# A change to a kernel

A Trainium2 kernel in raw Bass. Each change is traced through the code before it is run; then its result is given, and at the end why.

## The inputs

From the reference program:

~~~python
D_MODEL = 1024
BATCH = 1
SEQ = 512
DEPTH = 2
MEM_LEN = 256
EPS = 1e-6
Q_BLOCK = 128
A_HEADS = 8
A_QK_DIM = 64
A_V_DIM = 2 * A_QK_DIM
A_WIDTH = A_HEADS * A_V_DIM
B_WIDTH = D_MODEL // 2
CONV_W = 3
C_HEADS = 12
C_DIM = 128
C_WIDTH = C_HEADS * C_DIM
X_HEADS = 4
X_DIM = 128
X_WIDTH = X_HEADS * X_DIM
EVEN_MIX = A_WIDTH + B_WIDTH + X_WIDTH
ODD_MIX = C_WIDTH + X_WIDTH
EVEN_IN = 4 * A_WIDTH + 4 * B_WIDTH + 2 * X_WIDTH
ODD_IN = 4 * C_WIDTH + C_HEADS + 2 * X_WIDTH
CHUNK = 64
N_A_LAYERS = DEPTH // 2
N_B_LAYERS = DEPTH - N_A_LAYERS
SSM_GROUP = 16
N_GROUPS = D_MODEL // SSM_GROUP
SSM_STATE = 64
HEAD_DIM = 64
N_HEADS = D_MODEL // HEAD_DIM
D_FF = 2816
DT_MIN = 1e-3
DT_MAX = 1e-1
_drawn_inputs = setup_inputs
def setup_inputs(seed=0):
    out = dict(first_inputs(seed))
    for name, value in second_inputs(seed + 1).items():
        if name != "x":
            out[name + "_2"] = value
    return out
def setup_inputs(seed=0):
    import zlib
    import numpy as np
    out = dict(_drawn_inputs(seed))
    spreads = {}
    factors = {'e_norm_g': 2.681,
     'e_a_q_norm_g': 7.533,
     'e_a_k_norm_g': 7.351,
     'e_a_out_norm_g': 6.805,
     'e_b_conv_b': 8.0,
     'e_x_q_norm_g': 8.0,
     'e_x_k_norm_g': 8.0,
     'e_mem_norm_g': 8.0,
     'o_norm_g': 8.0,
     'o_c_q_norm_g': 8.0,
     'o_c_k_norm_g': 8.0,
     'o_x_q_norm_g': 8.0,
     'o_x_k_norm_g': 8.0,
     'o_mem_norm_g': 8.0,
     'a_norm_2': 56.072,
     'a_lam_re_2': 200.0,
     'kv_norm_2': 138.098,
     'k_norm_2': 200.0,
     'b_norm_2': 200.0,
     'b_q_norm_2': 200.0,
     'ffn_norm_2': 24.104,
     'ffn_conv_b_2': 35.752,
     'a_lam_im_2': 64.0,
     'a_b_re_2': 64.0,
     'a_b_im_2': 64.0,
     'a_c_re_2': 64.0,
     'a_c_im_2': 64.0,
     'a_log_dt_2': 64.0}
    for name, (base, spread) in spreads.items():
        noise = np.random.default_rng([zlib.crc32(name.encode()), seed]).standard_normal(out[name].shape)
        drawn = base * np.exp(spread * noise) if base else spread * noise
        out[name] = __import__('jax').numpy.asarray(drawn.astype(out[name].dtype))
    for name, factor in factors.items():
        out[name] = (out[name] * factor).astype(out[name].dtype)
    return out
~~~

## The kernel

This version passes the check below. Parts that the changes do not touch are left out, as marked.

~~~python
from contextlib import ExitStack
import concourse.bass as bass
from concourse import mybir
F32 = mybir.dt.float32
F32R = mybir.dt.float32r
I32 = mybir.dt.int32
ALU = mybir.AluOpType
ACT = mybir.ActivationFunctionType
AX_X = mybir.AxisListType.X
P = 128
SEQ, DM, MEM = 512, 1024, 256
TT = SEQ // P
KT = DM // P
DFF = 2816
EPS = 1e-6
BIG = -3.0e38
HL = 2
RAW = 2
LAM_INIT = 0.8 - 0.6 * 1.0
A_HEADS, C_HEADS, X_HEADS, SB_HEADS = 8, 12, 4, 16
# ... lines 21 to 27 stand in the diff
def down_order(kt, first=0):
    groups = down_groups(kt, first)
    return [(0, g) for g in groups] + [(1, g) for g in groups[-2:] + groups[:-2]]
def weight_units(w):
    units, gains = [], []
    def cols(mat, k0, kn, c):
        v = mat.rearrange("(k p) n -> p k n", p=P)
        half = kn // 2
# ... lines 36 to 73 left out
    for layer in range(2):
# ... lines 75 to 88 left out
class Stage:
    def __init__(self, kind, src=None, name=None, T=TT, n=0, h=None, y=None, kt=0, c=0, aux=None, kt_ready=None,
                 akind=None, heads=0, y0=0, operand=None, gate=None, us=None, prep=None, owed=None, ev=None,
                 wtype=None, nu=0, to=None, step=1, stage_at=0, hd=0, dst=0, layer=0, host=None, host_at=0, host_end=0, h_from=None,
                 tail=None, lead=None, mem=None, x=None, more=None, more_at=0, ahead=None, seven=None, rows=None):
        self.kind, self.src, self.name, self.T, self.n, self.h, self.y, self.kt = kind, src, name, T, n, h, y, kt
        self.c, self.aux, self.kt_ready, self.akind, self.heads, self.y0 = c, aux, kt_ready, akind, heads, y0
        self.operand, self.gate, self.us, self.prep, self.owed, self.ev = operand, gate, us, prep, owed, ev
        self.wtype, self.nu, self.to, self.step, self.stage_at = wtype, nu, to, step, stage_at
        self.hd, self.dst, self.layer = hd, dst, layer
        self.host, self.host_at, self.host_end, self.h_from = host, host_at, host_end, h_from
        self.tail, self.lead, self.mem, self.x = tail, lead, mem, x
        self.more, self.more_at, self.ahead, self.seven, self.rows = more, more_at, ahead, seven, rows
class Counts:
    def __init__(self):
        self.of, self.total, self.given = {}, {}, {}
    def mark(self, *key):
        assert key not in self.of, key
        self.total[key[0]] = self.total.get(key[0], 0) + 1
        self.of[key] = self.total[key[0]]
def build(nc, w, out, upto=None):
    units, unit_gain = weight_units(w)
    NU = len(units)
    with ExitStack() as ctx:
        def sb(name, shape, dt=F32):
            return ctx.enter_context(nc.sbuf_tensor(name, shape, dt))
        def sem(name):
            return ctx.enter_context(nc.semaphore(name))
        h = sb("h", [P, TT, DM])
        u_hi = sb("u_hi", [P, KT, SEQ], F32R)
        u_lo = sb("u_lo", [P, KT, SEQ], F32R)
        raw = sb("raw", [P, RAW, 4, 512])
        w_hi = sb("w_hi", [P, HL, 4, 512], F32R)
        w_lo = sb("w_lo", [P, HL, 4, 512], F32R)
        big = sb("big", [P, 22, SEQ])
# ... lines 124 to 129 left out
        att = sb("att", [P, 24, SEQ])
# ... lines 131 to 142 left out
        G = ctx.enter_context(nc.psum_tensor("G", [P, 4, 512], F32))
        X = ctx.enter_context(nc.psum_tensor("X", [P, 4, 512], F32))
# ... lines 145 to 175 left out
        for layer in range(2):
# ... lines 177 to 182 left out
        def gain(name, k=0):
            return par[:, at[name] + k:at[name] + k + 1]
# ... lines 185 to 202 left out
        mark = counts.mark
        plan = []
        freed = []
        gfreed = [[], [], [], []]
        state = dict(n=0, norm=0, chunk=0)
        tails, a_mixes = [], []
        def aux(*key, ready=True):
            freed.append(key)
            if ready:
                mark("aux_ready", len(freed) - 1)
            return len(freed) - 1
        def stage(kind, **fields):
            s = Stage(kind, **fields)
# ... lines 216 to 224 stand in the diff
                s.added = [("h_done", prev.i, 1, t) for t in range(TT)]
            else:
                s.cut, s.before = prev.dst, [("h_done", prev.i - 1, t) for t in range(TT)]
                s.added = [("h_done", prev.i, t) for t in range(TT)]
            for part in range(2):
                for t in range(TT):
                    mark("h_squared", s.i, part, t)
            for t in range(TT):
# ... lines 233 to 241 stand in the diff
            return s
        def plan_owed(q, m):
            q.aux = [] if m == 0 else q.aux
            q.aux.append(aux("operand", q.i, m))
# ... lines 246 to 290 left out
        def plan_chunks(items, hosts=(), owed=None):
# ... lines 292 to 446 left out
        def plan_down(kt, first=0, host=None, host_at=0, y=None):
# ... lines 448 to 454 left out
            G = len(s.groups)
# ... lines 456 to 473 left out
        def plan_seven(layer):
            s = Stage("seven", n=state["n"], c=state["chunk"], nu=2 * SEVEN, layer=layer, aux={})
            s.i = len(plan)
# ... lines 477 to 506 stand in the diff
            plan[-1].seven = s
# ... lines 508 to 704 left out
        seven = {s.n + u: s for s in plan if s.kind == "seven" for u in range(s.nu)}
        lo_pieces = [0 if n in seven else u[-1][1].stop for n, u in enumerate(units)]
        lo_before = [sum(lo_pieces[:n]) for n in range(NU + 1)]
        hi_pieces = [0 if n in seven else 1 if g is None else 4 for n, g in enumerate(unit_gain)]
        hi_before = [sum(hi_pieces[:n]) for n in range(NU + 1)]
        def at_(*key):
            return sems[key[0]], counts.of[key]
        def by(*key):
            given = counts.given.get(key[0], 0) + 1
            assert counts.of[key] == given, (key, counts.of[key], given)
            counts.given[key[0]] = given
            return sems[key[0]], 1
# ... lines 717 to 730 left out
        def product_at(s, j, p):
            return s.base + 7 * j + p + 1
        def ring(s, q):
            return (s.first + q // 2) % 2, slice(256 * (q % 2), 256 * (q % 2) + 256)
# ... lines 735 to 752 stand in the diff
        def gate_rows(j):
            return work[:, 2 + 2 * (j % 2):4 + 2 * (j % 2), :]
        def conv_rows(j):
            return att[:, 8 + 2 * (j % 2):10 + 2 * (j % 2), :]
        def value_rows_of(j):
            return big[:, 2 * (j + 1):2 * (j + 1) + 2, :]
        def two(b):
            return b.rearrange("p (a n) -> p a n", n=256)
        def chain_bank(j):
            return two(G[:, j % 2, :])
        by_row_pairs = [(0, 0), (0, 1), (1, 0), (1, 1), (0, 2), (0, 3), (1, 2), (1, 3)]
        def block_at(n, m):
            if n in rowwise:
                return bb[n] + (1, 2, 5, 6)[m]
# ... lines 767 to 778 stand in the diff
        h_loaded = sem("h_loaded")
        wc_loaded = sem("wc_loaded")
        mem_loaded = sem("mem_loaded")
        raw_loaded = [sem(f"raw_loaded{i}") for i in range(RAW)]
        w_hi_done = sem("w_hi_done")
        w_lo_done = sem("w_lo_done")
        blocks = sem("blocks")
        consts = sem("consts")
# ... lines 787 to 806 left out
        def link(name, eng, ins):
            chained[name] += 1
            ins.then_inc(chain[name], 1)
            eng.wait_ge(chain[name], chained[name])
# ... lines 811 to 835 left out
        def _(sp):
# ... lines 837 to 846 left out
            for k, (dst, src) in enumerate(loads[1:-1]):
                if k == 20 or k == 32:
                    n = 2 + k // 32
                    sp.wait_ge(w_hi_done, hi_before[n - 1])
                    sp.wait_ge(w_lo_done, lo_before[n - 1])
# ... lines 852 to 854 left out
                sp.dma_start(dst, src).then_inc(par_loaded, 16)
            def u_load(k):
# ... lines 857 to 862 stand in the diff
                    rows = dL.rearrange("(h t) g a n -> t h g a n", t=8)
                    for t in range(8):
                        for a in range(2):
                            sp.dma_start(rows[t][:, :, a, :],
# ... lines 867 to 888 left out
                for a in range(2):
                    if n == plan[sb_mix.values[a]].n + 5:
# ... lines 891 to 893 left out
                        sp.dma_start(row_before, dV[a, 0:SEQ].rearrange("(t p) n -> p t n", p=P))\
                          .then_inc(value_shifted, 16)
                if n == e_down.n + 2:
# ... lines 897 to 907 stand in the diff
                    unit_load(n)
                for lead, s in row_norms:
                    if n == lead:
# ... lines 911 to 914 left out
                        sp.dma_start(row_scale, w["ffn_norm"][s.rows].partition_broadcast(P)).then_inc(rows_loaded, 16)
# ... lines 916 to 931 left out
            rows = out.rearrange("(t p) n -> p t n", p=P)
# ... lines 933 to 938 left out
        def complex_mul(name, eng, V, dr, di, ar, ai, br, bi, t1, negate_im=False):
# ... lines 940 to 958 left out
        def _(pool):
            def do(ins):
                link("pool", pool, ins)
# ... lines 962 to 1055 left out
            def pool_s5_table():
                C, S, R = s5_Ct, s5_St, s5_Rt
# ... lines 1058 to 1093 left out
            def pool_o_rms(s, hd):
# ... lines 1095 to 1098 left out
                pool.wait_ge(*at_("o_summed", s.i, hd))
# ... lines 1100 to 1142 stand in the diff
                do(pool.tensor_scalar(qk_ss[:, 0:N], qk_ss[:, 0:N], q.hd * EPS, None, ALU.add))
# ... lines 1144 to 1166 left out
            for n in range(NUSED):
# ... lines 1168 to 1198 left out
                for last, s in tails:
# ... lines 1200 to 1214 stand in the diff
                kn = parts[-1][1].stop
                if unit_gain[n] is None:
                    if ks[0]:
                        return
                    nc.scalar.activation(w_hi[:, wb[n], 0:kn], raw[:, n % RAW, 0:kn], ACT.Copy).then_inc(w_hi_done, 1)
# ... lines 1220 to 1224 left out
            def stage_qk(s, m, lim):
                act.wait_ge(blocks, lim)
                scale = mem_rstd[:, m:m + 1] if s.ev == "memkv" else 1.0
# ... lines 1228 to 1236 left out
            def square_part(s, part, t):
# ... lines 1238 to 1240 left out
                nc.scalar.activation(junk[:, :, :].rearrange("p a b -> p (a b)")[:, c0:c1], h[:, t, c0:c1], ACT.Square,
                                     scale=DM ** -0.5, accum_out=ss[:, 4 * part + t:4 * part + t + 1]).then_inc(*by("h_squared", s.i, part, t))
# ... lines 1243 to 1274 left out
            def token_high(s, name):
                act.wait_ge(*at_("su_made", s.i, name))
                if name == "S1":
                    act.wait_ge(blocks, bb[s.n - 2] + 4)
                nc.scalar.activation(token_half(name)[0], token_sum(name), ACT.Copy)\
                    .then_inc(*by("su_high", s.i, name))
            def product_high(s, q):
                if q >= 7 * SEVEN:
# ... lines 1283 to 1293 stand in the diff
                    .then_inc(*by("sw_high", s.i, q))
# ... lines 1295 to 1300 stand in the diff
                    product_high(s, q + 3)
                    if q == 0:
                        token_high(s, "S3")
                    if p == 1:
                        act.wait_ge(blocks, product_at(s, j, 0))
# ... lines 1306 to 1325 stand in the diff
                        y_split(s.ahead, 0)
                    if j == SEVEN - 1 and p == 5:
                        w_high(s.n + s.nu)
                w_high(s.n + s.nu + 1)
            def owed_copy(q, m):
                dst = big_mk if q.ev == "memkv" else q.to[:, q.dst:q.dst + 4, :]
                act.wait_ge(*at_("aux_ready", q.aux[m]))
                nc.scalar.activation(dst[:, :, m * P:(m + 1) * P],
                                     X[:, q.aux[m] % 4, :].rearrange("p (a b) -> p a b", b=P), ACT.Copy,
                                     scale=gain(q.name)).then_inc(*by("operand", q.i, m))
# ... lines 1336 to 1529 left out
            for s in plan:
# ... lines 1531 to 1546 left out
                elif s.kind == "s5c":
                    for k in range(4):
                        c, half = k // 2, k % 2
# ... lines 1550 to 1565 left out
                        owed_copy(s.owed, m)
# ... lines 1567 to 1572 stand in the diff
                            act.wait_ge(s5_l_made, 16 * 16)
                            s5_load_zl(0)
                            s5_load_zl(1)
                        if s.ahead is not None and u == 1:
                            act.wait_ge(blocks, bb[n])
# ... lines 1578 to 1671 left out
                elif s.kind == "down":
                    if s.seven is None:
                        act.wait_ge(*at_(*s.y))
                    def y_high(l):
                        if not 0 <= l < len(s.loads):
                            return
                        if s.seven is not None:
                            act.wait_ge(*at_("s_y", s.seven.i, s.loads[l][-1] // 2 - 1))
                        act.wait_ge(blocks, bb[s.n + max(s.free_at[l] + 1, 0)])
# ... lines 1681 to 1684 left out
                        y_high(0)
# ... lines 1686 to 1691 stand in the diff
                        if s.tail is not None and p == len(s.groups):
# ... lines 1693 to 1713 left out
        def _(dve):
# ... lines 1715 to 1736 left out
            def w_low(n, ks=range(4)):
                if n >= NUSED or n in seven:
                    return
                for k in ks:
                    if k >= lo_pieces[n]:
                        continue
                    if unit_gain[n] is None:
                        dve.wait_ge(w_hi_done, hi_before[n] + 1)
                        V.tensor_tensor(w_lo[:, wb[n], k], raw[:, n % RAW, k], w_hi[:, wb[n], k].bitcast(F32),
                                        ALU.subtract).then_inc(w_lo_done, 1)
                    else:
                        name, k0 = unit_gain[n]
                        dve.wait_ge(w_hi_done, hi_before[n] + k + 1)
                        V.scalar_tensor_tensor(w_lo[:, wb[n], k], raw[:, n % RAW, k], gain(name, k0 + k),
                                               w_hi[:, wb[n], k].bitcast(F32), ALU.mult, ALU.subtract)\
                            .then_inc(w_lo_done, 1)
# ... lines 1753 to 1808 left out
            def conv(dst, src, cw, cb):
                link("dve", dve, V.tensor_scalar(dst, src, cw(2), cb, ALU.mult, ALU.add))
                link("dve", dve, V.scalar_tensor_tensor(dst[:, 1:SEQ], src[:, 0:SEQ - 1], cw(1), dst[:, 1:SEQ],
                                                        ALU.mult, ALU.add))
                return V.scalar_tensor_tensor(dst[:, 2:SEQ], src[:, 0:SEQ - 2], cw(0), dst[:, 2:SEQ],
                                              ALU.mult, ALU.add)
# ... lines 1815 to 1818 left out
            def product_low(s, q):
# ... lines 1820 to 1824 left out
                V.tensor_tensor(w_lo[:, r, :, c], weight_half(s, j, PRODUCTS[p][1]), w_hi[:, r, :, c].bitcast(F32),
# ... lines 1826 to 1872 stand in the diff
# ... lines 1873 to 1878 left out
                T = len(s.steps)
                maps = 2 if s.akind == "A" else 1
                if t < T:
                    hd, i = s.steps[t]
                    head = s.y0 + hd
                    L = MEM if s.akind == "X" else P * (i + 1)
# ... lines 1885 to 1909 left out
                if 1 <= t <= T:
                    i = s.steps[t - 1][1]
                    L = MEM if s.akind == "X" else P * (i + 1)
# ... lines 1913 to 2054 left out
            for s in plan:
# ... lines 2056 to 2061 left out
                elif s.kind == "chunk":
# ... lines 2063 to 2072 stand in the diff
                            if b != 6:
                                token_low(s.seven, {4: "S1", 5: "S2", 7: "S4"}[b])
                        if s.host is not None and s.host is not prep:
                            dve_slot(s.host, s.host_at + b)
                        if s.i == sb_mix.values[0] and b == 3:
                            V.memset(big[0:1, 20, :], 0.0).then_inc(*by("value_zero", sb_mix.i))
# ... lines 2079 to 2217 left out
        def _(pe):
            def bank(a):
                if a >= 4:
                    pe.wait_ge(*at_(*freed[a - 4]))
                return X[:, a % 4, :]
# ... lines 2223 to 2286 left out
            def pe_seven(s):
                for q in range(7 * SEVEN):
                    j, p = divmod(q, 7)
                    a, _ = PRODUCTS[p]
                    r, c = ring(s, q)
                    pe.wait_ge(*at_("sw_done", s.i, q))
# ... lines 2293 to 2317 stand in the diff
                    return
# ... lines 2319 to 2324 left out
                T = len(s.steps)
# ... lines 2326 to 2354 left out
                if 0 <= t - TURN < T:
# ... lines 2356 to 2358 left out
                    S = scores(s, t - TURN)
# ... lines 2360 to 2619 left out
    for name, value in inputs.items():
# ... lines 2621 to 2630 left out
~~~

## The check

Each version is built for the chip and then run in the instruction-level simulator with its race detector on. The run must end, and the outputs must be finite and agree with the reference within bounds. A version can fail by a data race, a semaphore race, a deadlock, NaN or inf, wrong values, a read of memory that it has not written, or a refusal by the build. The simulator fills memory that was never written with NaN and refuses most reads of bytes that still belong to an earlier tile.

## Change 1, to the kernel above

~~~diff
--- before.py
+++ after.py
@@ -21,7 +21,7 @@
 SB_TURN, SB_SUM = 3, 3
 TURN, VALUE, BACK = 3, 4, 7
 SEVEN = 10
-PRODUCTS = (("A11", "B11"), ("A12", "B21"), ("S1", "T1"), ("S2", "T2"), ("S4", "B22"), ("A22", "T4"), ("S3", "T3"))
+PRODUCTS = (("A11", "B11"), ("S1", "T1"), ("A12", "B21"), ("S2", "T2"), ("S4", "B22"), ("S3", "T3"), ("A22", "T4"))
 def down_groups(kt, first=0):
     groups = [range(k, min(k + 4, kt)) for k in range(0, kt, 4)]
     return groups[first:] + groups[:first]
@@ -216,9 +216,9 @@
             s.i = len(plan)
             plan.append(s)
             return s
-        def plan_tile_norm():
+        def plan_tile_norm(rows=None):
             prev = plan[-1]
-            s = Stage("tile_norm", T=TT, aux={})
+            s = Stage("tile_norm", T=TT, aux={}, rows=rows)
             s.i = ("tile_norm", prev.i)
             if prev.kind == "down":
                 s.cut, s.before = 512, [("h_done", prev.i, 0, t) for t in range(TT)]
@@ -233,9 +233,12 @@
                 mark("h_rms", s.i, t)
                 mark("xn_ready", s.i, t)
                 for b in range(2):
-                    s.aux[t, b] = aux("u_ready", s.i, t, b)
+                    kept = rows is not None and t >= 2
+                    s.aux[t, b] = aux("x_copied" if kept else "u_ready", s.i, t, b)
                     mark("u_hi_done", s.i, t, b)
                     mark("u_ready", s.i, t, b)
+                    if kept:
+                        mark("x_copied", s.i, t, b)
             prev.tail = state["lead"] = s
             tails.append((prev.n + prev.nu - 1, s))
             state["kt_ready"] = [("u_ready", s.i, TT - 1, k // 4) for k in range(KT)]
@@ -477,30 +480,37 @@
             plan[-1].seven = s
             s.norm = plan[-1].lead
             plan.append(s)
+            for name in ("A11", "A12"):
+                mark("joined", s.i, name)
             for name in ("S1", "S2", "S4", "S3"):
                 for sem_name in ("su_made", "su_high", "su_done"):
                     mark(sem_name, s.i, name)
             for j in range(SEVEN):
-                for name in ("T1", "T2", "T4", "T3"):
-                    mark("sw_made", s.i, j, name)
+                for name in ("T2", "T4"):
+                    mark("t_made", s.i, j, name)
                 for p in range(7):
                     mark("sw_high", s.i, 7 * j + p)
                     mark("sw_done", s.i, 7 * j + p)
-                s.aux[j] = aux("p4", s.i, j, ready=False)
-                for name in ("p1", "p5", "u2", "p4", "c11", "c12", "c21", "c22", "s_act", "s_y"):
+                s.aux[j] = aux("corner", s.i, j, "c21", ready=False)
+                for name in ("p1", "p5", "u2", "u3"):
+                    mark("part", s.i, j, name)
+                for name in ("c11", "c12", "c22", "c21"):
+                    mark("corner", s.i, j, name)
+                for name in ("s_act", "s_y"):
                     mark(name, s.i, j)
                 for m in range(2):
+                    mark("s_tap", s.i, j, m)
                     mark("s_conv", s.i, j, m)
-            gfreed[0].append(("c22", s.i, SEVEN - 2))
-            gfreed[1].append(("c22", s.i, SEVEN - 1))
-            gfreed[2].append(("c12", s.i, SEVEN - 1))
-            gfreed[3].append(("c11", s.i, SEVEN - 1))
+            gfreed[0].append(("corner", s.i, SEVEN - 2, "c22"))
+            gfreed[1].append(("corner", s.i, SEVEN - 1, "c22"))
+            gfreed[2].append(("corner", s.i, SEVEN - 1, "c12"))
+            gfreed[3].append(("corner", s.i, SEVEN - 1, "c11"))
             state["n"] += s.nu
             state["chunk"] += 1
             state["y"] = ("s_y", s.i, SEVEN - 1)
             return s
         def plan_ffn(layer):
-            plan_tile_norm().rows = layer
+            plan_tile_norm(layer)
             plan_chunks([("up", "T", dict(dst=0, layer=layer))])
             s = plan_seven(layer)
             plan_down(22).first_y = ("s_y", s.i, 0)
@@ -735,18 +745,36 @@
         A_HALF = {"A11": (slice(0, 4), slice(0, 256)), "A12": (slice(4, 8), slice(0, 256)),
                   "A22": (slice(4, 8), slice(256, 512)), "S1": (slice(0, 4), slice(256, 512))}
         SU = {"S2": 0, "S3": 1, "S4": 2}
-        RAW_HALF = {"B11": (0, 0), "B12": (0, 256), "B21": (1, 0), "B22": (1, 256)}
-        MADE = {"T1": 0, "T2": 1, "T3": 2, "T4": 3}
+        RAW_HALF = {"B11": (0, 0), "B21": (1, 0), "B22": (1, 256)}
         def token_half(name):
             if name in A_HALF:
                 k, c = A_HALF[name]
                 return u_hi[:, k, c], u_lo[:, k, c]
             return su_hi[:, SU[name]], su_lo[:, SU[name]]
+        def half_tile(o):
+            return att[:, o:o + 2, :].rearrange("p a (b n) -> p (a b) n", n=256)
+        def first_sum(j):
+            return half_tile(2 * (j % 2))
+        border_sum, long_sum = half_tile(4), half_tile(6)
         def weight_half(s, j, name):
-            if name in MADE:
-                return att[:, 2 * MADE[name]:2 * MADE[name] + 2, :].rearrange("p a (b n) -> p (a b) n", n=256)
+            if name == "T1":
+                return first_sum(j)
+            if name == "T3":
+                return border_sum
+            if name in ("T2", "T4"):
+                return long_sum
+            if name == "B21" and j % 2:
+                return raw[:, s.n % RAW, :, 256:512]
             u, c = RAW_HALF[name]
-            return raw[:, (s.n + 2 * j + u) % RAW, :, c:c + 256]
+            return raw[:, (s.n + u) % RAW, :, c:c + 256]
+        def quarter(s, j, name):
+            k, c = {"B11": (0, 1), "B12": (0, 0), "B21": (1, 1), "B22": (1, 0)}[name]
+            o = DFF * c + 256 * (j + 1)
+            return w["ffn_w_up"][s.layer][SEQ * k:SEQ * k + SEQ, o:o + 256].rearrange("(k p) n -> p k n", p=P)
+        sevens = [s for s in plan if s.kind == "seven"]
+        def x_copy(name):
+            k, c = (A_HALF | {"A21": A_HALF["S1"]})[name]
+            return big[:, 14:22, :][:, k, c]
         def token_sum(name):
             o = 6 + 2 * ("S1", "S2", "S3", "S4").index(name)
             return big[:, o:o + 2, :].rearrange("p a (b n) -> p (a b) n", n=256)
@@ -767,12 +795,37 @@
             if n - 1 in rowwise:
                 return bb[n - 1] + (3, 4, 7, 8)[m]
             return bb[n] + m + 1
+        def loaded_at(n):
+            return raw_loaded[n % RAW], 32 * (n // RAW + 1 - SEVEN * sum(s.n < n for s in sevens))
+        def first_at(s, j):
+            return 16 * (SEVEN // 2 * s.layer + j // 2 + 1)
+        def border_at(s, j):
+            return border_loaded, 16 * (SEVEN * s.layer + j + 1)
+        def b21_loaded(j):
+            return odd_b21_loaded if j % 2 else half_loaded["B21"]
+        def half_at(s, q):
+            j, p = divmod(q, 7)
+            name = PRODUCTS[p][1]
+            if name == "T1":
+                return first_summed[j % 2], first_at(s, j)
+            if name in ("T2", "T4"):
+                return at_("t_made", s.i, j, name)
+            if name == "T3":
+                return border_summed, 16 * (SEVEN * s.layer + j + 1)
+            if name == "B21":
+                return b21_loaded(j), first_at(s, j)
+            return half_loaded[name], 16 * (SEVEN * s.layer + j + 1)
         def unit_at(n):
             if n in seven:
                 s = seven[n]
                 return s.base + 7 * SEVEN - 2 * (s.n + s.nu - 1 - n)
             return block_at(n, 3)
         rows_loaded = sem("rows_loaded")
+        half_loaded = {name: sem(f"loaded_{name}") for name in RAW_HALF}
+        odd_b21_loaded = sem("odd_b21_loaded")
+        first_loaded = [sem(f"first_loaded{i}") for i in range(2)]
+        first_summed = [sem(f"first_summed{i}") for i in range(2)]
+        border_loaded, border_summed = sem("border_loaded"), sem("border_summed")
         par_loaded = sem("par_loaded")
         mem_gain_loaded = sem("mem_gain_loaded")
         lam_loaded = sem("lam_loaded")
@@ -857,6 +910,45 @@
                 sp.wait_ge(s5_u_stored[k], 16)
                 sp.dma_start(big[:, 8 + k, :].rearrange("p (g j) -> p g j", g=8),
                              dU[k].rearrange("(g h) (t j) -> (h t) g j", g=8, t=8)).then_inc(s5_u_loaded[k], 16)
+            def half_load(s, j, name):
+                if name == "B11" and j:
+                    sp.wait_ge(*at_("sw_done", s.i, 7 * (j - 1)))
+                elif name == "B22" and j:
+                    sp.wait_ge(*at_("t_made", s.i, j - 1, "T2"))
+                    sp.wait_ge(*at_("sw_done", s.i, 7 * (j - 1) + 4))
+                elif name == "B21" and j > 1:
+                    sp.wait_ge(*at_("t_made", s.i, j - 2, "T4"))
+                    sp.wait_ge(*at_("sw_done", s.i, 7 * (j - 2) + 2))
+                elif j == 0:
+                    n = s.n + RAW_HALF[name][0] - RAW
+                    sp.wait_ge(w_hi_done, hi_before[n + 1])
+                    sp.wait_ge(w_lo_done, lo_before[n + 1])
+                sp.dma_start(weight_half(s, j, name), quarter(s, j, name))\
+                    .then_inc(b21_loaded(j) if name == "B21" else half_loaded[name], 16)
+            def first_load(s, j):
+                if j >= 2:
+                    sp.wait_ge(*at_("sw_done", s.i, 7 * (j - 2) + 1))
+                    sp.wait_ge(*at_("t_made", s.i, j - 2, "T2"))
+                sp.dma_start(first_sum(j), quarter(s, j, "B11")).then_inc(first_loaded[j % 2], 16)
+            def border_load(s, j):
+                if j:
+                    sp.wait_ge(*at_("sw_done", s.i, 7 * (j - 1) + 5))
+                sp.dma_start(border_sum, quarter(s, j, "B12")).then_inc(border_loaded, 16)
+            def seven_loads(s):
+                half_load(s, 0, "B11")
+                sp.wait_ge(*at_("u_ready", s.norm.i, TT - 1, 1))
+                first_load(s, 0)
+                border_load(s, 0)
+                half_load(s, 0, "B22")
+                half_load(s, 0, "B21")
+                first_load(s, 1)
+                for j in range(1, SEVEN):
+                    half_load(s, j, "B11")
+                    half_load(s, j, "B21")
+                    if j + 1 < SEVEN:
+                        first_load(s, j + 1)
+                    half_load(s, j, "B22")
+                    border_load(s, j)
             for n in range(NUSED):
                 if n == 16:
                     sp.wait_ge(s5_k_stored, 16 * KT)
@@ -897,11 +989,14 @@
                     sp.wait_ge(*at_(*e_down.y))
                     sp.dma_start(mem_view, w["mem"].rearrange("(t p) n -> p t n", p=P)).then_inc(mem_loaded, 16)
                 if n >= 4:
+                    if n in seven:
+                        if n == seven[n].n:
+                            seven_loads(seven[n])
+                        continue
                     if n - RAW in seven:
                         s = seven[n - RAW]
-                        j, u = divmod(n - RAW - s.n, 2)
-                        sp.wait_ge(*at_("sw_done", s.i, 7 * j + 4 * u))
-                        sp.wait_ge(*at_("sw_made", s.i, j, "T3"))
+                        sp.wait_ge(*at_("sw_done", s.i, 7 * (SEVEN - 1) + (2, 4)[n - s.n - s.nu]))
+                        sp.wait_ge(*at_("t_made", s.i, SEVEN - 1, "T4"))
                     else:
                         sp.wait_ge(w_hi_done, hi_before[n - RAW + 1])
                         sp.wait_ge(w_lo_done, lo_before[n - RAW + 1])
@@ -1100,43 +1195,22 @@
                 do(pool.tensor_tensor(oss, oss, row_eps, ALU.add))
                 pool.tensor_tensor(orstd, oss, minus_half.to_broadcast([P, TT]), ALU.pow)\
                     .then_inc(*by("o_rms", s.i, hd))
-            def pool_token_sums(s):
-                tt = pool.tensor_tensor
-                whole = big[:, 14:22, :]
-                of = {name: whole[:, k, c] for name, (k, c) in
-                      (A_HALF | {"A21": A_HALF["S1"]}).items() if name != "S1"}
-                def join(name):
-                    k, c = (A_HALF | {"A21": A_HALF["S1"]})[name]
-                    do(tt(of[name], u_hi[:, k, c].bitcast(F32), u_lo[:, k, c].bitcast(F32), ALU.add))
-                def made(name, a, b, op):
-                    tt(token_sum(name), a, b, op).then_inc(*by("su_made", s.i, name))
-                    pool.wait_ge(*at_("su_made", s.i, name))
-                pool.wait_ge(*at_("u_ready", s.norm.i, TT - 1, 1))
-                join("A21")
-                join("A22")
-                made("S1", of["A21"], of["A22"], ALU.add)
-                join("A11")
-                made("S2", token_sum("S1"), of["A11"], ALU.subtract)
-                join("A12")
-                made("S4", of["A12"], token_sum("S2"), ALU.subtract)
-                made("S3", of["A11"], of["A21"], ALU.subtract)
-            def pool_weight_sums(s, j):
-                B = {name: weight_half(s, j, name) for name in (*RAW_HALF, *MADE)}
-                def made(name, a, b):
+            def pool_seven(s):
+                def onto_first(j):
+                    if j >= SEVEN:
+                        return
+                    pool.wait_ge(first_loaded[j % 2], first_at(s, j))
+                    pool.dma_start(first_sum(j), quarter(s, j, "B12"), accum_op=ALU.add).then_inc(first_summed[j % 2], 16)
+                def onto_border(j):
+                    pool.wait_ge(*border_at(s, j))
+                    pool.dma_start(border_sum, quarter(s, j, "B22"), accum_op=ALU.add).then_inc(border_summed, 16)
+                onto_first(0)
+                for j in range(SEVEN):
                     if j:
-                        q = 7 * (j - 1) + [x[1] for x in PRODUCTS].index(name)
-                        pool.wait_ge(*at_("sw_done", s.i, q))
-                    pool.tensor_tensor(B[name], B[a], B[b], ALU.subtract).then_inc(*by("sw_made", s.i, j, name))
-                for u in range(2):
-                    n = s.n + 2 * j + u
-                    pool.wait_ge(raw_loaded[n % RAW], 32 * (n // RAW + 1))
-                    if u == 0:
-                        made("T1", "B12", "B11")
-                pool.wait_ge(*at_("sw_made", s.i, j, "T1"))
-                made("T2", "B22", "T1")
-                pool.wait_ge(*at_("sw_made", s.i, j, "T2"))
-                made("T4", "B21", "T2")
-                made("T3", "B22", "B12")
+                        onto_first(j + 1)
+                    onto_border(j)
+                    if j == 0:
+                        onto_first(1)
             def pool_q_rms(q):
                 N = q.T * 512 // q.hd
                 pool.wait_ge(*at_("summed", q.i, q.T - 1))
@@ -1200,15 +1274,13 @@
                     if n == last:
                         pool_h_rms(s)
                 if n in seven and n == seven[n].n:
-                    pool_token_sums(seven[n])
-                    for j in range(SEVEN):
-                        pool_weight_sums(seven[n], j)
+                    pool_seven(seven[n])
         @block.scalar
         def _(act):
             def w_high(n, ks=range(4)):
                 if n >= NUSED or n in seven:
                     return
-                act.wait_ge(raw_loaded[n % RAW], 32 * (n // RAW + 1))
+                act.wait_ge(*loaded_at(n))
                 if n >= HL:
                     act.wait_ge(blocks, unit_at(n - HL))
                 parts = units[n]
@@ -1283,11 +1355,7 @@
                     return
                 j, p = divmod(q, 7)
                 name = PRODUCTS[p][1]
-                if name in MADE:
-                    act.wait_ge(*at_("sw_made", s.i, j, name))
-                else:
-                    n = s.n + 2 * j + RAW_HALF[name][0]
-                    act.wait_ge(raw_loaded[n % RAW], 32 * (n // RAW + 1))
+                act.wait_ge(*half_at(s, q))
                 act.wait_ge(blocks, s.base + q - 3 if q >= 4 else bb[s.n - 2] + 4 * (q // 2) + 4)
                 r, c = ring(s, q)
                 nc.scalar.activation(w_hi[:, r, :, c], weight_half(s, j, name), ACT.Copy)\
@@ -1295,6 +1363,13 @@
             def seven_silu(s, j):
                 act.wait_ge(*at_("s_conv", s.i, j, 1))
                 nc.scalar.activation(conv_rows(j), conv_rows(j), ACT.Silu).then_inc(*by("s_act", s.i, j))
+            def seven_tap(s, j, m):
+                c = 2 * (j + 1) + m
+                act.wait_ge(*at_("corner", s.i, j, "c21"))
+                act.wait_ge(*at_("corner", s.i, j, "c11"))
+                nc.scalar.activation(conv_rows(j)[:, m, :], gate_rows(j)[:, m, :], ACT.Identity,
+                                     bias=gain(f"f{s.layer}_cb", c), scale=gain(f"f{s.layer}_cw2", c))\
+                    .then_inc(*by("s_tap", s.i, j, m))
             def act_seven(s):
                 for q in range(7 * SEVEN):
                     j, p = divmod(q, 7)
@@ -1306,20 +1381,23 @@
                         if j >= 2:
                             act.wait_ge(*at_("s_conv", s.i, j - 2, 1))
                         nc.scalar.activation(gate_rows(j)[:, :, 0:256], chain_bank(j), ACT.Copy)\
-                            .then_inc(*by("p1", s.i, j))
-                    if p == 3:
-                        act.wait_ge(blocks, product_at(s, j, 2))
+                            .then_inc(*by("part", s.i, j, "p1"))
+                    if p == 2:
+                        act.wait_ge(blocks, product_at(s, j, 1))
                         nc.scalar.activation(value_rows_of(j)[:, :, 256:512], two(G[:, 2, :]), ACT.Copy)\
-                            .then_inc(*by("p5", s.i, j))
+                            .then_inc(*by("part", s.i, j, "p5"))
                     if p == 4:
                         act.wait_ge(blocks, product_at(s, j, 3))
-                        nc.scalar.activation(value_rows_of(j)[:, :, 0:256], chain_bank(j), ACT.Copy)\
-                            .then_inc(*by("u2", s.i, j))
+                        nc.scalar.activation(value_rows_of(j)[:, :, 0:256], chain_bank(j), ACT.Copy, scale=-1.0)\
+                            .then_inc(*by("part", s.i, j, "u2"))
                     if p == 6:
                         act.wait_ge(blocks, product_at(s, j, 5))
-                        nc.scalar.activation(gate_rows(j)[:, :, 256:512], two(X[:, s.aux[j] % 4, :]), ACT.Copy)\
-                            .then_inc(*by("p4", s.i, j))
-                    if p == 4 and j:
+                        nc.scalar.activation(gate_rows(j)[:, :, 256:512], chain_bank(j), ACT.Copy)\
+                            .then_inc(*by("part", s.i, j, "u3"))
+                    if p == 0 and j:
+                        seven_tap(s, j - 1, 0)
+                        seven_tap(s, j - 1, 1)
+                    if p == 3 and j:
                         seven_silu(s, j - 1)
                     if j == SEVEN - 1 and p == 4:
                         act.wait_ge(*at_(*s.ahead.first_y))
@@ -1567,6 +1645,13 @@
                 elif s.kind == "chunk":
                     if s.y_before is not None and s.host is None and s.ev != "up":
                         act.wait_ge(*at_(*s.y_before))
+                    if s.seven is not None:
+                        for t in (2, 3):
+                            for b in range(2):
+                                act.wait_ge(*at_("u_ready", s.lead.i, t, b))
+                                nc.scalar.activation(big[:, 14 + 4 * b:18 + 4 * b, t * P:t * P + P],
+                                                     X[:, s.lead.aux[t, b] % 4, :].rearrange("p (k n) -> p k n", n=P),
+                                                     ACT.Copy).then_inc(*by("x_copied", s.lead.i, t, b))
                     for u in range(s.nu):
                         n = s.n + u
                         if s.i == core.us[0] and u == 1:
@@ -1686,6 +1771,8 @@
                     y_high(1)
                     for p in range(s.nu):
                         if s.seven is not None and p == 0:
+                            seven_tap(s.seven, SEVEN - 1, 0)
+                            seven_tap(s.seven, SEVEN - 1, 1)
                             seven_silu(s.seven, SEVEN - 1)
                         for m in range(4 if p < s.hosted else 0):
                             act_slot(s.host, s.host_at + 4 * p + m)
@@ -1826,47 +1913,94 @@
                                 ALU.subtract).then_inc(*by("sw_done", s.i, q))
             def seven_conv(s, j, m):
                 c = 2 * (j + 1) + m
-                dve.wait_ge(*at_("c21", s.i, j))
-                conv(conv_rows(j)[:, m, :], gate_rows(j)[:, m, :], lambda i: gain(f"f{s.layer}_cw{i}", c),
-                     gain(f"f{s.layer}_cb", c)).then_inc(*by("s_conv", s.i, j, m))
+                dst, src = conv_rows(j)[:, m, :], gate_rows(j)[:, m, :]
+                dve.wait_ge(*at_("s_tap", s.i, j, m))
+                link("dve", dve, V.scalar_tensor_tensor(dst[:, 1:SEQ], src[:, 0:SEQ - 1], gain(f"f{s.layer}_cw1", c),
+                                                        dst[:, 1:SEQ], ALU.mult, ALU.add))
+                V.scalar_tensor_tensor(dst[:, 2:SEQ], src[:, 0:SEQ - 2], gain(f"f{s.layer}_cw0", c), dst[:, 2:SEQ],
+                                       ALU.mult, ALU.add).then_inc(*by("s_conv", s.i, j, m))
             def seven_y(s, j):
                 y = value_rows_of(j)
                 dve.wait_ge(*at_("s_act", s.i, j))
                 V.tensor_tensor(y, y, conv_rows(j), ALU.mult).then_inc(*by("s_y", s.i, j))
-            def seven_late_half(s, j):
-                value, gate = value_rows_of(j)[:, :, 256:512], gate_rows(j)[:, :, 256:512]
+            def seven_join(s, name):
+                k, c = A_HALF[name]
+                V.tensor_tensor(x_copy(name), u_hi[:, k, c].bitcast(F32), u_lo[:, k, c].bitcast(F32), ALU.add)\
+                    .then_inc(*by("joined", s.i, name))
+            def token_made(s, name, a, b, op):
+                V.tensor_tensor(token_sum(name), a, b, op).then_inc(*by("su_made", s.i, name))
+            def token_sums(s, b):
+                if b == 0:
+                    for t in (2, 3):
+                        for half in range(2):
+                            dve.wait_ge(*at_("x_copied", s.norm.i, t, half))
+                    token_made(s, "S1", x_copy("A21"), x_copy("A22"), ALU.subtract)
+                    dve.wait_ge(*at_("u_ready", s.norm.i, 1, 1))
+                    seven_join(s, "A11")
+                    dve.wait_ge(*at_("su_made", s.i, "S1"))
+                    dve.wait_ge(*at_("joined", s.i, "A11"))
+                    token_made(s, "S2", token_sum("S1"), x_copy("A11"), ALU.subtract)
+                if b == 1:
+                    seven_join(s, "A12")
+                    dve.wait_ge(*at_("su_made", s.i, "S2"))
+                    dve.wait_ge(*at_("joined", s.i, "A12"))
+                    token_made(s, "S4", token_sum("S2"), x_copy("A12"), ALU.add)
+                    token_made(s, "S3", x_copy("A11"), x_copy("A21"), ALU.subtract)
+            def seven_c22(s, j):
+                value = value_rows_of(j)[:, :, 256:512]
+                dve.wait_ge(*at_("part", s.i, j, "u3"))
+                V.tensor_tensor(value, value, chain_bank(j), ALU.subtract).then_inc(*by("corner", s.i, j, "c22"))
+            def seven_c21(s, j):
+                gate = gate_rows(j)[:, :, 256:512]
                 dve.wait_ge(blocks, product_at(s, j, 6))
-                dve.wait_ge(*at_("p4", s.i, j))
-                V.tensor_tensor(gate, chain_bank(j), gate, ALU.add).then_inc(*by("c21", s.i, j))
-                V.tensor_tensor(value, chain_bank(j), value, ALU.add).then_inc(*by("c22", s.i, j))
+                V.tensor_tensor(gate, two(X[:, s.aux[j] % 4, :]), gate, ALU.add).then_inc(*by("corner", s.i, j, "c21"))
+            def long_sum_made(s, j, name):
+                if name == "T2":
+                    if j:
+                        dve.wait_ge(*at_("sw_done", s.i, 7 * (j - 1) + 6))
+                    dve.wait_ge(first_summed[j % 2], first_at(s, j))
+                    dve.wait_ge(*half_at(s, 7 * j + 4))
+                    V.tensor_tensor(long_sum, first_sum(j), weight_half(s, j, "B22"), ALU.add)\
+                        .then_inc(*by("t_made", s.i, j, name))
+                else:
+                    dve.wait_ge(*at_("sw_done", s.i, 7 * j + 3))
+                    dve.wait_ge(*half_at(s, 7 * j + 2))
+                    V.tensor_tensor(long_sum, long_sum, weight_half(s, j, "B21"), ALU.add)\
+                        .then_inc(*by("t_made", s.i, j, name))
             def dve_seven(s):
                 for q in range(7 * SEVEN):
                     j, p = divmod(q, 7)
                     product_low(s, q + 2)
+                    if p == 0:
+                        long_sum_made(s, j, "T2")
+                    if p == 3:
+                        long_sum_made(s, j, "T4")
                     if q == 0:
                         token_low(s, "S3")
                     if j and p == 0:
-                        seven_late_half(s, j - 1)
-                    if j and p in (1, 3):
-                        seven_conv(s, j - 1, p // 2)
-                    if p == 2:
-                        dve.wait_ge(blocks, product_at(s, j, 1))
-                        dve.wait_ge(*at_("p1", s.i, j))
+                        seven_c21(s, j - 1)
+                    if j and p in (1, 2):
+                        seven_conv(s, j - 1, p - 1)
+                    if p == 3:
+                        dve.wait_ge(blocks, product_at(s, j, 2))
+                        dve.wait_ge(*at_("part", s.i, j, "p1"))
                         gate = gate_rows(j)[:, :, 0:256]
                         V.tensor_tensor(gate, two(G[:, 3, :]), gate, ALU.add)\
-                            .then_inc(*by("c11", s.i, j))
+                            .then_inc(*by("corner", s.i, j, "c11"))
                     if j and p == 4:
                         seven_y(s, j - 1)
                     if p == 5:
                         dve.wait_ge(blocks, product_at(s, j, 4))
-                        dve.wait_ge(*at_("u2", s.i, j))
+                        dve.wait_ge(*at_("part", s.i, j, "u2"))
                         value = value_rows_of(j)[:, :, 0:256]
-                        V.tensor_tensor(value, two(G[:, 2, :]), value, ALU.add).then_inc(*by("c12", s.i, j))
+                        V.tensor_tensor(value, two(G[:, 2, :]), value, ALU.add).then_inc(*by("corner", s.i, j, "c12"))
+                    if p == 6:
+                        seven_c22(s, j)
                     if j == SEVEN - 1 and p == 5:
                         y_rest(s.ahead, 0)
                     if j == SEVEN - 1 and p == 6:
                         w_low(s.n + s.nu)
-                seven_late_half(s, SEVEN - 1)
+                seven_c21(s, SEVEN - 1)
             def dve_slot(s, t):
                 if not 0 <= t < s.slots:
                     return
@@ -2063,10 +2197,15 @@
                     n = s.n + s.nu - 1
                     for b in range(8):
                         m = b - 4
-                        if s.nu == 4 and b % 2 == 0 and (s.x is None or b < 6):
+                        if s.seven is not None:
+                            if b == 0:
+                                w_low(s.n + 1)
+                        elif s.nu == 4 and b % 2 == 0 and (s.x is None or b < 6):
                             w_low(s.n + b // 2 + 1)
                         elif s.nu == 2 and b % 4 < 3 and (s.tail is None or b < 4):
                             w_low(s.n + b // 4 + 1, ((0,), (1,), (2, 3))[b % 4])
+                        if s.seven is not None:
+                            token_sums(s.seven, b)
                         if s.seven is not None and b >= 4:
                             if b % 2 == 0:
                                 product_low(s.seven, b // 2 - 2)
@@ -2293,25 +2432,25 @@
                     if j == 0 and a[0] == "S":
                         pe.wait_ge(*at_("su_done", s.i, a))
                     if p == 0:
-                        pe.wait_ge(*(at_("c22", s.i, j - 2) if j >= 2 else at_(*gfreed[j][s.c - 1])))
+                        pe.wait_ge(*(at_("corner", s.i, j - 2, "c22") if j >= 2 else at_(*gfreed[j][s.c - 1])))
                     elif p == 1:
-                        pe.wait_ge(*(at_("c11", s.i, j - 1) if j else at_(*gfreed[3][s.c - 1])))
+                        pe.wait_ge(*(at_("corner", s.i, j - 1, "c12") if j else at_(*gfreed[2][s.c - 1])))
                     elif p == 2:
-                        pe.wait_ge(*(at_("c12", s.i, j - 1) if j else at_(*gfreed[2][s.c - 1])))
+                        pe.wait_ge(*(at_("corner", s.i, j - 1, "c11") if j else at_(*gfreed[3][s.c - 1])))
                     elif p == 3:
-                        pe.wait_ge(*at_("p1", s.i, j))
+                        pe.wait_ge(*at_("part", s.i, j, "p1"))
                     elif p == 4:
-                        pe.wait_ge(*at_("p5", s.i, j))
-                    elif p == 6:
-                        pe.wait_ge(*at_("u2", s.i, j))
-                    b = bank(s.aux[j]) if p == 5 else G[:, (j % 2, 3, 2, j % 2, 2, None, j % 2)[p], :]
+                        pe.wait_ge(*at_("part", s.i, j, "p5"))
+                    elif p == 5:
+                        pe.wait_ge(*at_("part", s.i, j, "u2"))
+                    b = bank(s.aux[j]) if p == 6 else G[:, (j % 2, 2, 3, j % 2, 2, j % 2)[p], :]
                     x = token_half(a)
                     for m in range(2):
                         o = slice(c.start + m * P, c.start + (m + 1) * P)
                         for k in range(4):
                             ins = three(b[:, 256 * m:256 * m + 256], (w_hi[:, r, k, o], w_lo[:, r, k, o]),
-                                        (x[0][:, k, :], x[1][:, k, :]), p in (0, 1, 2, 5) and m == 0 and k == 0,
-                                        m == 1 and k == 3, onto=p in (3, 4, 6))
+                                        (x[0][:, k, :], x[1][:, k, :]), p in (0, 1, 2, 6) and m == 0 and k == 0,
+                                        m == 1 and k == 3, onto=p in (3, 4, 5))
                     ins.then_inc(blocks, 1)
             def pe_slot(s, t):
                 if not 0 <= t < s.slots:
~~~

### Trace

1. Hunks, in the diff's order.
- `PRODUCTS` is reordered: p = 0..6 is B11, T1, B21, T2, B22, T3, T4.
- `plan_tile_norm(rows)` frees four X banks by `x_copied`.
- `plan_seven` gets new marks: `joined`, `t_made`, `part`, `corner`, `s_tap`.
- `weight_half` now names att[0:4] for T1, att[4:6] for T3, att[6:8] for T2/T4, and quarters of `raw`.
- New targets are `loaded_at`, `half_at` and DMA semaphores.
- SP runs `seven_loads`, and later seven units `continue`.
- Pool issues only accumulating DMAs.
- ACT does `seven_tap`, moved copies and X copies.
- DVE does the token sums, T2/T4, c22, c21 and a shorter conv.
- PE has new bank and wait tables.

2. Is the algebra still a product? S1=A21-A22, S2=S1-A11, S4=S2+A12, S3=A11-A21; T1=B11+B12, T2=T1+B22, T3=B12+B22, T4=T2+B21. U2 = A11B11+S2T2 = (A21-A22)T2 - A11(B12+B22). The G[2] chain is S1T1+S4B22 = (A21-A22)T2+(A12-A11)B22. Minus U2 it gives A11B12+A12B22, matching `scale=-1.0`. u3 = U2+S3T3 = A21B11-A22T2; adding A22T4 gives A21B11+A22B21. S1T1-u3 = A21B12+A22B22, as `seven_c22` subtracts. All four corners are right.

3. PSUM. p0, p3, p5 accumulate in G[j%2]; p1, p4 in G[2]; p2 in G[3]; p6 in X. Starts are `p in (0, 1, 2, 6)`, the rest `onto`. p3 waits `part p1`, p4 waits `p5`, p5 waits `u2`: each copy leaves before the next add. p0 of j waits c22(j-2), the last reader of the chain bank; p1 waits c12(j-1), p2 waits c11(j-1). For j=0 these become gfreed[2] and gfreed[3], swapped consistently. c22 waits u3, so ACT and DVE never read one bank together.

4. Counts of marks. ACT emits p1, p5, u2, u3 at p=1,2,4,6; marks are in that order. DVE emits c11 (p3), c12 (p5), c22 (p6), then c21 at the next p0; the marks say c11, c12, c22, c21. The last c21 follows the loop. T2/T4 and S1, S2, S4, S3 agree as well. `x_copied` is marked and emitted for t=2,3 and b=0,1. The `by` assert holds.

5. X copies. The last four transposes of the norm use four distinct X banks, so t=3 never needs t=2's copy. ACT waits `u_ready` for each before reading, so DVE has left the bank. `big[14+4b:18+4b, tP:tP+P]` fills A21 (14:18) and A22 (18:22), tokens 256:512. DVE waits all `x_copied` before S1, and `u_ready (1,1)` before joining A11 and A12 from `u_hi`/`u_lo`. S2 and S4 wait on their operands' semaphores. S3 reads A11 after the `joined` wait. A21 is no longer read from `u_hi`, which S1 overwrites. `rows` is 0 for the first layer; `rows is not None` handles that.

6. Raw slots. B11 is at slot s.n%2, 0:256; odd B21 at the same slot, 256:512; even B21 and B22 share the other slot. B21 with j=1 takes no branch: is it unguarded? The slot's old unit s.n-2 was waited for by B11 with j=0 earlier on SP, so it closes. B21 j>=2 waits T4(j-2) and sw_done 7(j-2)+2; B22 waits T2 and p4 of j-1; B11 waits p0 of j-1. Those are every reader of the quarter.

7. Return to whole units. Unit s.n+20 waits sw_done 63+2 and T4(9), covering B11(9) and odd B21(9); s.n+21 waits 63+4, covering B22(9) and B21(8). `loaded_at`: with s.n=100, n=120 gives 32*(60+1-10)=32*51, and 50 even units precede it, so 51 loads. Odd s.n also removes ten per slot.

8. First and border sums. `first_load(j)` waits sw_done of T1(j-2) and T2(j-2), and both imply the old accumulate finished. Pool waits `first_loaded` at 16*(5*layer+j//2+1) before accumulating. The Trainium skill's DMA page requires the earlier DMA's semaphore before an accumulate on the same bytes, and puts accumulate on the GpSimd queue: both hold. `border_load` waits T3(j-1), p=5. Each semaphore has one DMA in flight: the next is issued only after a consumer of the full count. The initial att writes follow `u_ready(…, TT-1, 1)`, the point after which the old T tiles were written.

9. Deadlock at a middle trip, j. ACT at (j,0) wants T2(j). DVE at (j,0) first does product_low(j,p2), whose high half ACT made at (j-1,6), then T2, which needs B22(j); SP gets there after sw_done 7(j-1)+4. Border(j) then waits p5 of j-1. ACT at (j,3) wants T4; DVE reaches it after conv(j-1,1), whose taps ACT issued at (j,0) after c21(j-1). That c21 follows T2 on DVE. ACT's silu at p3 waits conv at p2, and y at p4 waits silu. DVE c22 at (j,6) waits ACT u3 at (j,6), behind B21(j+1), which needs only T4(j-1). Pool's order first(j+1), border(j) matches SP's. No cycle is found.

10. End of the loop. At (9,5) ACT's `w_high(s.n+s.nu)` waits sw_done 65 and T4(9), already emitted at (9,3), and blocks 68. c22(9) follows at p6. Last taps precede the last silu in the down stage, after c21(9).

11. Conv moved to ACT. Tap waits c21 and c11, so all 512 columns are present; Identity with pointer scale and bias is an ordinary ACTIVATE. The riskiest write is `conv_rows(j)` by ACT against `seven_y(s, j-2)` on DVE. The c21(j) wait comes from a DVE instruction issued well after that y, at (j-1,4). The Trainium skill's VectorE page says the next Vector operation is normally held until the pipe empties, although a drain is not itself a visibility fence; many semaphore-carrying instructions lie between. The wait closes it. `gate_rows(j)` reuse still waits s_conv(j-2,1), itself behind the tap. y's reads of c12 and c22 are covered by the `corner` count in the tap.

12. Unseen places. `continue` also skips the `row_norms` loads that follow `unit_load(n)`; the leads are computed in left-out lines. A lead inside a seven would lose a load, but this is not shown. `quarter` takes B11 from columns at DFF; whether that is the gate half stands in left-out lines. Operands of the new DVE instructions take at most one input from PSUM, and att space is unchanged.

13. Weighing. No printed line leads to a fault. The riskiest access is ACT's write of `conv_rows(j)`, closed by `act.wait_ge(*at_("corner", s.i, j, "c21"))`; the column choice and the skipped row loads remain as residual doubt. The forecast is a pass.

Verdict before the run: it passes the check (chance of passing: 75 in 100).

### Result

The version passed the check. It also gave the right result on a Trainium2 chip.

## Why change 1 passed

A near version failed with a semaphore race:

~~~text
SemaphoreRace: Activation (I-4177) waits for semaphore $186 loaded_B21 >= 16, which can be met by SP (I-547) (incremented it to 16) and also by SP (I-551) (incremented it to 32): on hardware the wait may pass after either.
~~~

From that version to this one:

~~~diff
--- before.py
+++ after.py
@@ -802,4 +802,6 @@
         def border_at(s, j):
             return border_loaded, 16 * (SEVEN * s.layer + j + 1)
+        def b21_loaded(j):
+            return odd_b21_loaded if j % 2 else half_loaded["B21"]
         def half_at(s, q):
             j, p = divmod(q, 7)
@@ -811,4 +813,6 @@
             if name == "T3":
                 return border_summed, 16 * (SEVEN * s.layer + j + 1)
+            if name == "B21":
+                return b21_loaded(j), first_at(s, j)
             return half_loaded[name], 16 * (SEVEN * s.layer + j + 1)
         def unit_at(n):
@@ -819,4 +823,5 @@
         rows_loaded = sem("rows_loaded")
         half_loaded = {name: sem(f"loaded_{name}") for name in RAW_HALF}
+        odd_b21_loaded = sem("odd_b21_loaded")
         first_loaded = [sem(f"first_loaded{i}") for i in range(2)]
         first_summed = [sem(f"first_summed{i}") for i in range(2)]
@@ -919,5 +924,6 @@
                     sp.wait_ge(w_hi_done, hi_before[n + 1])
                     sp.wait_ge(w_lo_done, lo_before[n + 1])
-                sp.dma_start(weight_half(s, j, name), quarter(s, j, name)).then_inc(half_loaded[name], 16)
+                sp.dma_start(weight_half(s, j, name), quarter(s, j, name))\
+                    .then_inc(b21_loaded(j) if name == "B21" else half_loaded[name], 16)
             def first_load(s, j):
                 if j >= 2:
~~~

The place most likely to break is B21's completion count. `seven_loads` issues `half_load(s, 1, "B21")` with no wait of its own. The `half_load(s, 1, "B11")` before it on SP waits only `sw_done` of product 0. Nothing printed orders B21(1) after the increments of B21(0), or after the waits on B21(0), which are ACT's for product 2 and DVE's for T4.

In the near version both loads incremented `half_loaded["B21"]`. The message shows the result: ACT's wait on `loaded_B21 >= 16` could be met by I-547 or by I-551, likely B21(0) and B21(1). The data quarters differ; only the counter was shared.

Here `return odd_b21_loaded if j % 2 else half_loaded["B21"]` gives each parity its own counter. `half_at` and `dma_start` both use it, and `first_at` counts five loads per parity per layer: layer 0 waits for 16, 32, 48, 64, 80. From j=2 on, B21(j) waits T4(j-2) and `sw_done` 7(j-2)+2. Both of these follow waits for the full B21(j-2) count, so each counter has one load in flight.

The rule comes from the message and from the Trainium skill's DMA page, which asks for one semaphore per in-flight slot because a later DMA's engine increments can fill an earlier wait.

The chip run of this version was right; the near version was not run on a chip.

The trace in hindsight. The forecast was right. Step 6 came nearest: it found that B21(1) takes no branch and that B21(j) waits T4(j-2) and `sw_done` 7(j-2)+2. It used them only for the bytes and never named `odd_b21_loaded`. Step 8 proved one DMA in flight for the first and border sums, not for B21.

Step 9 is false in "needs only T4(j-1)": B21(j+1) also waits `sw_done` 7(j-1)+2, and B11(j+1) ahead of it on SP waits `sw_done` 7j.

Step 8's account of the old att tiles stands in the removed lines: `pool_token_sums` waited for `u_ready` before `pool_weight_sums` wrote them. Step 12's row loads and step 12's B11 columns rested on left-out lines; the pass settles these for this check.

To carry over. When a change splits loads into buffers by parity and waits for each load's own count, check that each completion semaphore also has only one load in flight: find the wait that orders the next load's increments after the previous load's full count, or after every wait on that count, apart from the waits that protect the bytes.
